# A change to a kernel

A Trainium2 kernel in raw Bass. Each change is traced through the code before it is run; then its result is given, and at the end why.

## The inputs

From the reference program:

~~~python
D_MODEL = 1024
BATCH = 1
SEQ = 512
DEPTH = 1
GRID_W = 64
CTX_LEN = 256
RET_HEADS = 4
RET_DK = 128
RET_DV = 128
RET_CHUNK = 128
GLA_HEADS = 4
GLA_DK = 64
GLA_DV = 128
GLA_RANK = 16
GLA_TAU = 16.0
GLA_CHUNK = 64
RET_WIDTH = RET_HEADS * RET_DV
GLA_WIDTH = GLA_HEADS * GLA_DV
D_MIX = RET_WIDTH + GLA_WIDTH
D_FF = 2816
N_MOD = 9
ROPE_BASE = 10000.0
EPS = 1e-6
IN_WIDTHS = (RET_HEADS * RET_DK, RET_HEADS * RET_DK, RET_WIDTH, RET_WIDTH,
             GLA_HEADS * GLA_DK, GLA_HEADS * GLA_DK, GLA_WIDTH, GLA_WIDTH, GLA_RANK, GLA_RANK)
IN_COLS = sum(IN_WIDTHS)
IN_SPLITS = tuple(int(v) for v in np.cumsum(IN_WIDTHS)[:-1])
N_ATTN_HEADS = 8
HEAD_DIM = 64
ATTN_WIDTH = N_ATTN_HEADS * HEAD_DIM
N_RG_BLOCKS = 8
RG_WIDTH = 512
RG_BLOCK = RG_WIDTH // N_RG_BLOCKS
MIX_WIDTH = ATTN_WIDTH + RG_WIDTH
IN_COLS_2 = 3 * ATTN_WIDTH + 2 * RG_WIDTH
DILATED_PATTERNS = ((128, 1), (512, 4), (2048, 16))
BAND_BLOCK = 64
ROPE_THETA = 10000.0
CONV_WIDTH = 4
RG_C = 8.0
def setup_inputs(seed=0):
    out = dict(first_inputs(seed))
    for name, value in second_inputs(seed + 1).items():
        if name != "x":
            out[name + "_2"] = value
    return out
def setup_inputs(seed=0):
    import zlib
    import numpy as np
    out = dict(_drawn_inputs(seed))
    spreads = {}
    factors = {'norm1_w': 5.843,
     'ret_norm_w': 6.61,
     'gla_norm_w': 6.976,
     'norm3_w': 6.271,
     'rg_a_b_2': 8.0,
     'rg_x_b_2': 8.0,
     'norm_cross_g_2': 8.0,
     'norm_mem_g_2': 6.988,
     'norm_mlp_g_2': 5.491}
    for name, (base, spread) in spreads.items():
        noise = np.random.default_rng([zlib.crc32(name.encode()), seed]).standard_normal(out[name].shape)
        drawn = base * np.exp(spread * noise) if base else spread * noise
        out[name] = jnp.asarray(drawn.astype(out[name].dtype))
    for name, factor in factors.items():
        out[name] = (out[name] * factor).astype(out[name].dtype)
    return out
~~~

## The kernel

This version passes the check below. Parts that the changes do not touch are left out, as marked.

~~~python
import math
from contextlib import ExitStack
import numpy as np
import concourse.bass as bass
from concourse import mybir
P = 128
D = 1024
KC = D // P
LAT, CTX = 512, 256
TOK = LAT + CTX
HALF = TOK // 2
DFF = 2816
# ... lines 13 to 18 left out
RING = 4
# ... lines 20 to 25 left out
N_FFN = sum(2 * g + KC for g in FF_GROUPS)
# ... lines 27 to 48 left out
P_WIN2 = P_FFN2 + N_FFN
P_WOUT2 = P_WIN2 + 28
P_CQ = P_WOUT2 + 8
# ... lines 52 to 54 left out
assert all(p % RING == 0 for p in (P_WIN, P_WOUT, P_FFN2, P_WIN2, P_WOUT2, P_CQ, P_CO, P_MLP, N_PANELS))
# ... lines 56 to 63 left out
WIN = [("rq", 0, 1), ("rq", 1, 1), ("rq", 2, 1), ("rq", 3, 1), ("rg", 4, 1), ("rg", 5, 1), ("rg", 6, 1), ("rg", 7, 1),
       ("rk", 8, 1), ("rk", 9, 1), ("rk", 10, 1), ("rk", 11, 1), ("rv", 12, 4), ("gv", 16, 4), ("gk", 20, 1), ("gk", 21, 1),
       ("gq", 22, 1), ("gq", 23, 1), ("gg", 24, 1), ("gg", 25, 1), ("gg", 26, 1), ("gg", 27, 1)]
WIN_ALONE = 18
WIN_CONTEXT = 16
# ... lines 69 to 75 stand in the diff
P_BUFS = 8
LAG = 3
GROUP = 4
# ... lines 79 to 83 left out
LT = LAT // P
# ... lines 85 to 94 left out
def build(nc, x_t, ctx_t, cond, ada_t, vecs, panels, lr_w, gate_w, decays, rope_grid, u_tab, level_masks, diag2, ident_h,
          ada_p, cond_t, mem_t, positions, rope_pp_h, window_bias, rg_w, out):
# ... lines 97 to 99 left out
    with ExitStack() as stack:
        KB = 1024
        origin = -(-nc.sbuf_base // 64) * 64
        def at(name, cols, offset, dt=f32, rows=P):
            return nc.alloc_sbuf_tensor_at(name, [rows, cols], dt, offset=origin + offset)
        R_RAW, R_HI, R_LO, R_XL, R_XC, R_H, R_G = 0, 16 * KB, 32 * KB, 48 * KB, 64 * KB, 72 * KB, 120 * KB
        R_TMP, R_ADA, R_VEC = 168 * KB, 180 * KB, 202 * KB
# ... lines 107 to 110 left out
        x_ctx = at("x_ctx", KC * CTX, R_XC)
        h_hi = at("h_hi", KC * TOK, R_H, f32r)
        h_lo = at("h_lo", KC * TOK, R_H + 24 * KB, f32r)
        g_hi = at("g_hi", KC * TOK, R_G, f32r)
        g_lo = at("g_lo", KC * TOK, R_G + 24 * KB, f32r)
        R_MORE = 207 * KB + 896
        g1_hi = at("g1_hi", 4 * TOK, R_G, f32r)
        g1_lo = at("g1_lo", 4 * TOK, R_G + 12 * KB, f32r)
        h32 = [at(f"h32_{kc}", TOK, R_G + (18 + 6 * (kc % 4) + 3 * (kc // 4)) * KB) for kc in range(KC)]
        t_hi = [at(f"t_hi{j}", 3 * HALF, R_G + 24 * KB + j * 4608, f32r) for j in range(4)]
        t_lo_at = [R_G + 42 * KB] + [R_MORE + j * 4608 for j in range(3)]
# ... lines 122 to 129 left out
        ada_f = [at(f"ada_f{kc}", ADA_COLS, R_H + 8 * kc * KB if kc < 6 else R_G + (24 + 8 * (kc - 6)) * KB) for kc in range(KC)]
        ada_row = at("ada_row", 512, R_G + 6 * KB)
        ada_w = at("ada_w", ADA_RING * D, R_ADA)
        cond_b = at("cond_b", 2 * D, R_ADA + 12 * KB)
        cond_s = at("cond_s", 2 * KC, R_TMP + 10 * KB)
        cond_w = at("cond_w", 32 * KC, R_TMP + 10 * KB + 128)
        ada_prod = at("ada_prod", D, R_ADA + 20 * KB, bf16)
# ... lines 137 to 147 left out
        gate_sb = [at("gate_sb_f", 256, R_VEC + 3904, rows=LR_ROWS), at("gate_sb_b", 256, R_MORE + 13824, rows=LR_ROWS)]
        ident = at("ident", P, R_VEC + 5440)
        rq = at("rq", HEADS * LAT, R_G)
        rk = at("rk", HEADS * TOK, R_G + 8 * KB)
        rg = at("rg", HEADS * LAT, R_G + 20 * KB)
        gg = at("gg", HEADS * LAT, R_G + 28 * KB)
        gf = at("gf", 2 * TOK, R_G + 36 * KB)
        gb = at("gb", 2 * TOK, R_G + 42 * KB)
        rv = at("rv", LT * 512, R_ADA)
        gv = at("gv", LT * 512, R_ADA + 8 * KB)
        gq = at("gq", 2 * LAT, R_ADA + 16 * KB)
# ... lines 159 to 163 left out
        lr_both = at("lr_both", KC * LR_ROWS, R_ADA, f32r)
        lr_parts = lr_both[:, :].rearrange("p (k c) -> p k c", c=LR_ROWS)
        lr_t = at("lr_t", TOK, R_ADA + 4 * KB, rows=LR_ROWS)
        gate_y = [at(f"gate_y{b}", TOK, R_ADA + (9 + 6 * b) * KB) for b in range(2)]
        gate_e = [at(f"gate_e{b}", TOK, R_ADA + (12 + 6 * b) * KB) for b in range(2)]
        o_hi = at("o_hi", KC * LAT, R_H, f32r)
        o_lo = at("o_lo", KC * LAT, R_H + 16 * KB, f32r)
        c_hi = at("c_hi", KC * LAT, R_G + 8 * KB, f32r)
        c_lo = at("c_lo", KC * LAT, R_G + 24 * KB, f32r)
        co_hi = at("co_hi", HEADS * LAT, R_H + 16 * KB, f32r)
        co_lo = at("co_lo", HEADS * LAT, R_H + 40 * KB, f32r)
        r_rows = at("r_rows", LAT, R_ADA)
        r_cols = at("r_cols", 2 * LT, R_VEC + 4928)
        decay_f = at("decay_f", UW + 640, R_H + 16 * KB)
        decay_b = at("decay_b", UW + 640, R_H + 40 * KB)
        s_ring = [at(f"s_ring{b}", LAT, R_H + (22 + 24 * b) * KB) for b in range(2)]
        u_sb = at("u_sb", UW, R_TMP + 8 * KB)
        o_sb = at("o_sb", LAT, R_TMP + 6 * KB)
        o_sq = at("o_sq", LAT, R_ADA + 20 * KB)
        o_pair = [o_sb, at("o_pair1", LAT, R_TMP + 10 * KB)]
        f_pair = [o_sq, at("f_pair1", LAT, R_ADA + 16 * KB)]
        ctx_x = at("ctx_x", 2 * LAT, R_H + 16 * KB)
        s_gla = at("s_gla", 2 * TILES * LAT, R_G)
        ctx_k = [at(f"ctx_k{hp}", 2 * CTX, R_G + (12 + 12 * hp) * KB) for hp in range(2)]
        q_lv = at("q_lv", 2 * LAT, R_ADA)
        k_lv = at("k_lv", 2 * LAT, R_ADA + 4 * KB)
        d_lv = at("d_lv", 4 * LAT, R_H + 32 * KB)
        cum = at("cum", 4 * LAT, R_H + 40 * KB)
# ... lines 192 to 198 left out
        aq = at("aq", 4 * LAT, R_G)
        ak = at("ak", 4 * LAT, R_G + 8 * KB)
        av = at("av", LT * 512, R_G + 16 * KB)
        ru = at("ru", 4 * LAT, R_G + 24 * KB)
        ry = at("ry", 4 * LAT, R_G + 32 * KB)
        ck = at("ck", HEADS * CTX, R_G + 40 * KB)
        cv = at("cv", 2 * 512, R_G + 44 * KB)
        cs_in = at("cs_in", 2 * LAT, R_ADA)
        pos_i = at("pos_i", LAT, R_ADA + 4 * KB, i32)
        angle = at("angle", LAT, R_ADA + 6 * KB)
        turns = at("turns", LAT, R_ADA + 8 * KB)
        cs2 = at("cs2", 2 * LAT, R_TMP + 8 * KB)
        mem_sq = at("mem_sq", KC * CTX, R_ADA + 10 * KB)
        mem_sum = at("mem_sum", CTX, R_ADA + 18 * KB)
        mem_rms = at("mem_rms", 2, R_VEC + 5088)
        r_mem = at("r_mem", CTX, R_ADA + 21 * KB)
# ... lines 215 to 225 stand in the diff
        rg_rs = [at("rg_r0", 2 * LAT, R_G + 16 * KB), at("rg_r1", 2 * LAT, R_XC)]
        rg_is = [at("rg_i0", 2 * LAT, R_G + 20 * KB), at("rg_i1", 2 * LAT, R_XC + 4 * KB)]
        rg_t = at("rg_t", 2 * LAT, R_ADA + 17 * KB)
        rg_h = at("rg_h", 2 * LAT, R_TMP)
        ps = stack.enter_context(nc.psum_tensor("ps", [P, 8 * 512], f32))
        def bank(b, n=512, c0=0):
            return ps[:, b * 512 + c0:b * 512 + c0 + n]
# ... lines 233 to 237 left out
        hi_done, lo_done, panel_done = sem("hi_done"), sem("lo_done"), sem("panel_done")
# ... lines 239 to 253 left out
        mem_loaded, pos_loaded, win2_evac, cs_arg, cs_ready, rope2_done, bias_loaded, rg_loaded, cq_evac = (
            sem(n) for n in ("mem_loaded", "pos_loaded", "win2_evac", "cs_arg", "cs_ready", "rope2_done", "bias_loaded", "rg_loaded", "cq_evac"))
        a_scores, a_max, a_exp, a_prob, a_trans, a_copied, a_values = (
            sem(n) for n in ("a_scores", "a_max", "a_exp", "a_prob", "a_trans", "a_copied", "a_values"))
        rg_conv, rg_gates, rg_sig, rg_la, rg_exp, rg_v, rg_root, rg_hid = (
            sem(n) for n in ("rg_conv", "rg_gates", "rg_sig", "rg_la", "rg_exp", "rg_v", "rg_root", "rg_hid"))
# ... lines 260 to 276 left out
        keys_ready = sem("keys_ready")
# ... lines 278 to 285 left out
        def done(p):
            return p + RING + 1
        def token_cols(T):
            return [(0, 0, LAT), (1, LAT, CTX)] if T == TOK else [(0, 0, T)]
# ... lines 290 to 297 left out
        def columns_of(buf, c0, T):
            if T == LAT:
                return buf[:, c0:c0 + T]
            return buf[:, c0:c0 + T].rearrange("p (h n) -> p h n", h=2)
        def h_at(kc, token):
            return kc * LAT + token if token < LAT else KC * LAT + kc * CTX + token - LAT
# ... lines 304 to 312 left out
        class Norm:
            def __init__(self, n, T, A, B, last=False):
                self.n, self.T, self.A, self.B, self.last = n, T, A, B, last
                self.xn0 = {2: 3, 3: 4, 4: 4, 7: 5}.get(n, n) * KC
# ... lines 317 to 320 left out
            def segs(self):
                s = [(x_lat, LAT, 0, 0)]
                return s + [(x_ctx, CTX, LAT, 1)] if self.T == TOK else s
# ... lines 324 to 378 left out
        def half_slot(buf, j):
            return buf[:, j * 512:(j + 1) * 512]
        def late_half(buf, kc):
            return buf[:, kc * TOK + HALF:(kc + 1) * TOK]
        def late_halves(buf, e):
            return buf[:, 2 * e * TOK:2 * (e + 1) * TOK].rearrange("p (k n) -> p k n", k=2)[:, :, HALF:TOK]
        def split_of(m):
            return (c_hi, c_lo) if m.n == 5 else (h_hi, h_lo)
        def outputs_of(A):
            return (o_hi, o_lo) if A is SELF else (co_hi, co_lo)
        def attention_items(heads, q, k, v, dk, keys, n0, p0, s0):
            return dict(heads=heads, q=q, k=k, v=v, dk=dk, keys=keys, n0=n0, h0=p0, s0=s0, n=heads * LT)
# ... lines 391 to 407 stand in the diff
                return 2 * j + e, it
            return divmod(n, LT)
        QK_BANKS = (5, 7)
        NORM_BANKS = (1, 3)
        V_BANKS = {"v": (0, 2, 4, 6), "cv": (2, 4), "rv": (0, 1, 2, 3, 4, 5), "gv": (6, 7, 0, 1, 2, 3)}
        FILL_BANK = 5
        WIN_BANK = {n: 2 * (first % RING) for n, (_, first, _) in enumerate(WIN)}
# ... lines 415 to 424 left out
        def _(sp):
# ... lines 426 to 453 left out
            for p in range(2 * L1_SIZES[0]):
                first_panel(p)
                for k in {3: (0, 1, 2), 5: (3, 4), 7: (5, 6)}.get(p, ()):
# ... lines 457 to 484 left out
        def _(pool):
            def gla_distances():
                for hp in range(2):
                    pool.wait_ge(cum_ready, hp + 1)
                    pool.wait_ge(panel_done, done(P_WOUT - 1))
# ... lines 490 to 544 left out
        def _(act):
# ... lines 546 to 550 left out
            def round_panel(s, turn, p_done=None):
                act.wait_ge(raw_ready[s], turn * 16)
                if p_done is not None:
                    act.wait_ge(panel_done, done(p_done))
                sl = slice(s * PANEL, (s + 1) * PANEL)
                act.activation(whi[:, sl], raw[:, sl], ACT.Copy).then_inc(hi_done, 1)
            def round_ahead(p0, i, c):
                q = p0 + c + 2
                round_panel(q % RING, i + (q // RING + 1), i * RING + (q - RING))
            def square(m, kc):
# ... lines 561 to 566 left out
                buf = act_a[:, 0:TOK] if kc == 0 else squares[kc % 2]
                for xs, n, c0, _ in m.segs():
                    ins = act.activation(buf[:, c0:c0 + n], xs[:, kc * n:(kc + 1) * n], ACT.Square)
# ... lines 570 to 590 left out
            def memory_hi():
                for kc in range(KC):
                    act.activation(h_hi[:, KC * LAT + kc * CTX:KC * LAT + (kc + 1) * CTX], x_ctx[:, kc * CTX:(kc + 1) * CTX], ACT.Copy,
                                   scale=vcol("norm_mem_g_2", kc)).then_inc(mem_hi, 1)
            def mix_root():
# ... lines 596 to 599 left out
                act.activation(r_mem[:, :], bank(5, CTX), ACT.Copy).then_inc(lat_rows, 1)
            def norm_parts(m):
                act.wait_ge(stats_ready, m.n + 1)
                act.activation(rms[:, 0:TILES], bank(4, TILES), ACT.Sqrt, bias=eps_t).then_inc(root_ready, 1)
                for j, (_, n, c0, _) in enumerate(m.segs()):
# ... lines 605 to 609 left out
                    if j == 0:
                        round_panel((P_WIN + 3) % RING, (P_WIN + 3) // RING + 1, P_WIN - 1)
# ... lines 612 to 644 left out
            def hidden_up(G):
# ... lines 646 to 648 left out
                def hidden(i, early=False):
                    for u in range(f_per):
# ... lines 651 to 661 left out
                        act.wait_ge(panel_done, done(G["p_up"] + i * RING + u * per_f))
# ... lines 663 to 673 left out
            def first_rounded(f):
                act.wait_ge(panel_done, done(2 * f))
# ... lines 676 to 686 left out
            def round_operand(m, j):
# ... lines 688 to 692 left out
                if pair_unit(m) == 0:
                    act.wait_ge(panel_done, done(p - 4 + j // 2))
                elif j < 6:
                    act.wait_ge(prod_done, 6 * (m - 1) + j + 1)
                else:
                    act.wait_ge(panel_done, done(p - 1))
# ... lines 699 to 711 left out
            def pair_products(m):
# ... lines 713 to 732 left out
                act.wait_ge(panel_done, done(pair_panel(m) + 1))
# ... lines 734 to 740 left out
            def first_layer():
                for f in range(L1_SIZES[0]):
                    first_rounded(f)
                act.wait_ge(panel_done, done(L1_DOWN[0] - 1))
# ... lines 745 to 794 left out
            def head_hi(j):
                act.wait_ge(o_scaled, j + 1)
                act.wait_ge(pv_done, 6 * HEADS)
                act.wait_ge(panel_done, done(P_WOUT - 1))
                src = rg[:, j * LAT:(j + 1) * LAT]
                act.activation(o_hi[:, j * LAT:(j + 1) * LAT], src, ACT.Copy).then_inc(ohi_done, 1)
            def gate_step(n):
# ... lines 802 to 806 left out
                elif n == 3:
                    gate_unit(3)
                    gate_unit(4)
                elif n == 5:
# ... lines 811 to 827 left out
            def round_for(p0, p1, first, n_p):
                for q in range(p0 + first + (2 if first == 0 else 3), min(p0 + first + n_p + 3, p1 + 2)):
                    round_panel(q % RING, q // RING + 1, q - RING)
            def projected(n, b):
                kind, first, n_p = WIN[n]
                if n:
                    round_for(P_WIN, P_WOUT, first, n_p)
                act.wait_ge(panel_done, done(P_WIN + first + n_p - 1))
                j = first % 4
                if kind == "rq":
                    act.activation(rq[:, j * LAT:(j + 1) * LAT], bank(b), ACT.Copy, scale=P ** -0.5).then_inc(win_evac, 1)
                elif kind in ("rk", "gk"):
                    j = first - 20 if kind == "gk" else j
                    dst = (rk if kind == "rk" else gk)[:, j * TOK:(j + 1) * TOK]
                    act.activation(dst, bank(b, TOK), ACT.Copy).then_inc(win_evac, 1)
                elif kind == "gq":
                    j = first - 22
                    act.activation(gq[:, j * LAT:(j + 1) * LAT], bank(b), ACT.Copy, scale=64 ** -0.5).then_inc(win_evac, 1)
                elif kind in ("rg", "gg"):
# ... lines 847 to 858 left out
            def input_projection():
                act.wait_ge(h_ready, H_BEFORE[2])
                act.dma_start(rope_cs[:, :], rope_grid).then_inc(rope_loaded, 16)
                for n in range(WIN_ALONE):
# ... lines 863 to 867 left out
                    if n == WIN_CONTEXT - 1:
                        act.wait_ge(u_loaded, 16)
                        act.wait_ge(lsig_ready, 1)
                        act.wait_ge(panel_done, done(P_WIN + WIN[WIN_CONTEXT - 1][1]))
# ... lines 872 to 907 left out
            def gla():
# ... lines 909 to 917 left out
                for u in range(1, TOP + 1):
# ... lines 919 to 927 left out
                    if u in (7, 8):
                        q = P_WOUT + u - 5
                        round_panel(q % RING, q // RING + 1, q - RING)
# ... lines 931 to 953 left out
            def unit_copy(hp, u):
                for m in (-1,) if u == 2 else (MASKED, TOP - 1, TOP) if u == TOP else ():
# ... lines 956 to 962 left out
                    for a in range(2):
# ... lines 964 to 966 left out
                        elif m == MASKED:
# ... lines 968 to 972 left out
                        elif m == TOP:
# ... lines 974 to 997 left out
                    act.activation(o_hi[:, j * LAT:(j + 1) * LAT], o_pair[a][:, :], ACT.Copy).then_inc(ohi_done, 1)
            def input_projection2():
# ... lines 1000 to 1005 stand in the diff
                            q = P_WIN2 + first + 3 + c
                            if step:
                                rg_step(3, step)
                            round_panel(q % RING, q // RING + 1, q - RING)
                    else:
# ... lines 1011 to 1019 stand in the diff
                    if kind == "q":
                        act.wait_ge(win2_evac, n)
                    if kind in ("q", "k"):
                        dst = {"q": aq, "k": ak}[kind]
                        act.activation(dst[:, j * LAT:(j + 1) * LAT], bank(b), ACT.Copy).then_inc(win2_evac, 1)
                    elif kind == "y":
# ... lines 1026 to 1032 stand in the diff
                        if kind == "v":
                            act.wait_ge(rg_hid, 3)
                        for t, vb in enumerate(V_BANKS[kind]):
# ... lines 1036 to 1043 left out
            def rg_step(c, step):
                rg_r, rg_i = rg_rs[c % 2], rg_is[c % 2]
                if step == 0:
                    act.wait_ge(rg_gates, c + 1)
                    if c >= 2:
                        act.wait_ge(rg_hid, c - 1)
# ... lines 1050 to 1053 left out
                    ins.then_inc(rg_sig, 1)
                elif step == 1:
                    act.wait_ge(rg_la, c + 1)
                    link(act.activation(rg_t[:, :], rg_r[:, :], ACT.Tanh))
                    act.activation(rg_r[:, :], rg_r[:, :], ACT.Exp, scale=-1.0).then_inc(rg_exp, 1)
                else:
                    act.wait_ge(rg_v, c + 1)
# ... lines 1061 to 1067 stand in the diff
                N = A["n0"] + n
                sl = N % P_BUFS
                act.wait_ge(a_max, N + 1)
                if A is CROSS:
                    act.wait_ge(a_trans, N - P_BUFS + 1)
                row = prob_row(N, A["keys"])
                src = row if A is SELF else bank(SCORE_BANKS[n % 4], A["keys"])
                it = item(A, n)[1]
                act.activation(row, src, ACT.Exp, bias=stat[:, sl:sl + 1],
                               scale=float(A["dk"]) ** -0.5 if A is SELF else r_cols[:, it:it + 1],
                               accum_out=stat[:, P_BUFS + sl:P_BUFS + sl + 1]).then_inc(a_exp, 1)
            def transposed(A, m):
# ... lines 1080 to 1086 stand in the diff
                act.wait_ge(a_values, 2 * c + 2 if A is SELF else A["h0"] + c + 1)
# ... lines 1088 to 1093 stand in the diff
                        recurrent_hi(n - 4)
                    if n >= GROUP:
                        m = n - GROUP
                        if m % 8 == 0 and m >= 16:
                            act.wait_ge(a_values, m // 4 - 2)
                        if m == 8:
                            act.wait_ge(mix_ready, SELF["s0"])
                        transposed(SELF, m)
                        if m % 8 == 5 and 8 < m < 24:
                            merged(SELF, m // 8 - 1)
                merged(SELF, HEADS - 2)
                merged(SELF, HEADS - 1)
            def cross_attention():
                for n in range(CROSS["n"] + LAG):
                    if n < CROSS["n"]:
                        exponential(CROSS, n)
                    if n >= LAG:
                        m = n - LAG
                        hd, it = item(CROSS, m)
                        if it == 0 and hd >= 2:
                            act.wait_ge(a_values, CROSS["h0"] + hd - 1)
                        transposed(CROSS, m)
                        if it == 0 and hd:
                            merged(CROSS, hd - 1)
                merged(CROSS, HEADS - 1)
            def cross_queries():
                for j in range(4):
                    q = P_CQ + j + 2
                    round_panel(q % RING, q // RING + 1, q - RING)
                    if j == 0:
                        late_root(norms[5])
                    act.wait_ge(panel_done, done(P_CQ + j))
# ... lines 1126 to 1150 left out
            for G in GROUPS[0:3]:
# ... lines 1152 to 1155 left out
                elif G["n"] == 1:
# ... lines 1157 to 1160 left out
            outputs_and_squares(P_WOUT2, norms[5])
            cross_queries()
            cross_attention()
            for c, q in enumerate(range(P_CO + 2, P_CO + 6)):
                round_panel(q % RING, q // RING + 1, q - RING)
# ... lines 1166 to 1168 left out
            round_panel(2, (P_MLP + 2) // RING + 1, P_CO + 2)
# ... lines 1170 to 1181 left out
        def _(dve):
# ... lines 1183 to 1263 left out
            def norm(m):
# ... lines 1265 to 1267 left out
                for kc in range(KC + 1):
# ... lines 1269 to 1277 left out
                    if kc > 0 and not m.last:
# ... lines 1279 to 1282 left out
                        for j, (_, n, c0, _) in enumerate(m.segs()):
                            sl = slice(m.at(k, c0), m.at(k, c0) + n)
                            src = prod[:, b + c0:b + c0 + n]
                            if m.B is None:
# ... lines 1287 to 1298 left out
            def memory_lo():
                for kc in range(KC):
                    dve.wait_ge(mem_hi, kc + 1)
                    sl, src = slice(KC * LAT + kc * CTX, KC * LAT + (kc + 1) * CTX), x_ctx[:, kc * CTX:(kc + 1) * CTX]
# ... lines 1303 to 1312 left out
            def hidden_up(G):
# ... lines 1314 to 1316 left out
                with dve.Fori(0, G["g"] // f_per) as i:
                    for u in range(f_per):
                        f = G["f0"] + i * f_per + u
                        b = (u % 2) * TOK
                        dve.wait_ge(panel_done, done(G["p_up"] + i * RING + (u + 1) * per_f - 1))
# ... lines 1322 to 1348 left out
            def first_output(f):
                dve.wait_ge(panel_done, done(2 * f + 1))
# ... lines 1351 to 1395 left out
            def first_down(n, o):
# ... lines 1397 to 1399 left out
                else:
                    dve.wait_ge(panel_done, done(q))
# ... lines 1402 to 1404 left out
                add(x_ctx[:, o * CTX:(o + 1) * CTX], bank(2 * c + 1, CTX, LAT - HALF), gates[:, o + KC:o + KC + 1]).then_inc(down_evac, 1)
# ... lines 1406 to 1481 left out
            def hidden_down(G):
                T = G["T"]
                def output(o, c):
                    dve.wait_ge(panel_done, done(G["p_down"] + o))
# ... lines 1486 to 1525 left out
            def residual(p0, o0, gate, m):
                for o in range(KC):
                    dve.wait_ge(panel_done, done(p0 + o))
# ... lines 1529 to 1587 left out
            def pair_sums(hp):
# ... lines 1589 to 1597 left out
                kf, kb = ctx_k[hp][:, 0:CTX], ctx_k[hp][:, CTX:2 * CTX]
                dve.memset(ctx_k[hp][:, CTX - 1:CTX + 1], 0.0)
                dve.memset(C[1].rearrange("p (t i) -> p t i", t=LT)[:, :, 0:1], 0.0)
                scan(kf[:, 0:CTX - 1][:, ::-1], f[:, LAT + 1:TOK][:, ::-1], CTX - 1)
                scan(kb[:, 1:CTX], b[:, LAT:TOK - 1], CTX - 1).then_inc(ctx_arg, 1)
# ... lines 1603 to 1614 left out
            def context_scaled(hp):
                q, k = gq[:, hp * LAT:(hp + 1) * LAT], gk[:, hp * TOK:(hp + 1) * TOK]
                kf, kb = ctx_k[hp][:, 0:CTX], ctx_k[hp][:, CTX:2 * CTX]
# ... lines 1618 to 1747 left out
            def input_projection2():
                def scaled_in(n):
                    dve.wait_ge(panel_done, done(P_WIN2 + n))
# ... lines 1751 to 1769 left out
                def rotate(j):
                    for step in range(4):
                        rotate_step(j, step)
# ... lines 1773 to 1787 left out
            def rotate_step(j, step):
                dst = (aq if j < 4 else ak)[:, (j % 4) * LAT:(j % 4 + 1) * LAT]
                if step == 0:
                    dve.wait_ge(win2_evac, 8 + j + 1)
                    if j:
                        dve.wait_ge(rope2_done, j)
                    link(dve.stream_shuffle(rope_tmp[:, :], dst, SWAP16))
                elif step == 1:
                    link(dve.tensor_tensor(rope_tmp[:, :], rope_tmp[:, :], cs2[:, LAT:2 * LAT], ALU.mult))
                elif step == 2:
                    link(dve.tensor_tensor(dst, dst, cs2[:, 0:LAT], ALU.mult))
# ... lines 1799 to 1815 stand in the diff
                scale = float(A["dk"]) ** -0.5
                for n in range(A["n"] + 1):
                    N = A["n0"] + n
                    if n < A["n"]:
# ... lines 1820 to 1825 left out
                        if A is SELF:
                            it = item(A, n)[1]
                            link(dve.tensor_tensor_reduce(out=row, in0=bank(SCORE_BANKS[n % 4]), in1=bias_sb[:, it * LAT:(it + 1) * LAT], scale=1.0,
# ... lines 1829 to 1831 left out
                        factor = -scale if A is SELF else r_cols[:, LT + item(A, n)[1]:LT + item(A, n)[1] + 1]
# ... lines 1833 to 1840 left out
                    if A is SELF:
                        between_items(n)
                    if A is SELF and n % 8 == 6 and n >= 16:
                        low_output(A, n // 8 - 2)
                    if A is CROSS and n % LT == LT - 1 and n >= LT:
                        low_output(A, n // LT - 1)
# ... lines 1847 to 1852 stand in the diff
                dve.tensor_tensor(lo[:, sl], bank(4 + c % 2), hi[:, sl].bitcast(f32), ALU.subtract).then_inc(mix_ready, 1)
            def rg_convolution(c):
                dve.wait_ge(win2_evac, c + 1)
# ... lines 1856 to 1861 left out
            def rg_gated(c):
                rg_r, rg_i = rg_rs[c % 2], rg_is[c % 2]
                dve.wait_ge(rg_sig, c + 1)
# ... lines 1865 to 1870 left out
            def rg_scans(c):
# ... lines 1872 to 1883 left out
                dve.tensor_tensor(ru[:, sl], rg_h[:, 0:LAT], ry[:, sl], ALU.mult).then_inc(rg_hid, 1)
                dve.wait_ge(rg_hid, c + 1)
            def recurrent_lo(c):
                dve.wait_ge(ohi_done, 8 + c + 1)
                sl = slice((4 + c) * LAT, (5 + c) * LAT)
                dve.tensor_tensor(o_lo[:, sl], ru[:, c * LAT:(c + 1) * LAT], o_hi[:, sl].bitcast(f32), ALU.subtract).then_inc(mix_ready, 1)
# ... lines 1890 to 1916 left out
            for G in GROUPS[0:3]:
# ... lines 1918 to 1924 left out
                elif G["n"] == 1:
# ... lines 1926 to 1929 left out
            attention(SELF)
            dve.wait_ge(xn_ready, 5 * KC)
            residual(P_WOUT2, L1_OUTS + 4 * KC, None, norms[5])
            token_factors(norms[5])
            attention(CROSS)
            for c in range(RING):
                dve.wait_ge(panel_done, done(P_CO + c))
# ... lines 1937 to 1953 left out
        def _(pe):
            def product3(out, lhs, rhs, first, last):
                pe.matmul(out, lhs[0], rhs[0], start=first, stop=False)
                pe.matmul(out, lhs[0], rhs[1], start=False, stop=False)
                return pe.matmul(out, lhs[1], rhs[0], start=False, stop=last)
            def panel_product(s, banks, act_hi, act_lo, cols, n_k=KC, ready=None, off=0, at_=h_at, k0=0, k1=None):
                for kc in range(k0, n_k if k1 is None else k1):
                    if ready is not None:
# ... lines 1962 to 1969 left out
            def first_pair(p0, banks, h_base, cols, at_=h_at, hi=h_hi, lo=h_lo, late=None):
                for c in range(2):
                    pe.wait_ge(lo_done, p0 + c + 1)
                for kc in range(KC):
# ... lines 1974 to 1982 left out
                    if late is not None and kc == (3 if late.n == 4 else 4):
# ... lines 1984 to 2179 left out
            def panel_rows(s, k, banks, tiles=TILES, t0=0, first=False, last=False, freed=None):
                for c in range(2):
                    for t in range(tiles):
                        if freed and first and c == 0:
# ... lines 2184 to 2186 left out
                        ins = product3(bank(banks[t]), (h_hi[:, a], h_lo[:, a]), (whi[:, w], wlo[:, w]),
                                       first and c == 0, last and c == 1)
# ... lines 2189 to 2195 left out
            def gate_step(n):
# ... lines 2197 to 2209 left out
                elif n == 3:
                    gate_unit(3)
                    gate_unit(4)
                elif n == 5:
                    gate_unit(5)
                    gate_unit(6)
                elif n == 7:
# ... lines 2217 to 2226 left out
            def project(n, b0, last_use):
                kind, first, n_p = WIN[n]
                T = TOK if kind in ("rk", "gk") else LAT
                banks = V_BANKS[kind] if kind in V_BANKS else [b0 + b for b, _, _ in token_cols(T)]
                free = max(last_use.get(b, 0) for b in (banks[0:2] if kind == "gv" else banks))
# ... lines 2232 to 2238 left out
                for c in range(n_p):
                    p = P_WIN + first + c
                    pe.wait_ge(lo_done, p + 1)
                    if kind in V_BANKS:
                        panel_rows(p % RING, 2 * c, banks, first=c == 0, last=c == n_p - 1, freed=freed if kind == "gv" else None)\
# ... lines 2244 to 2292 left out
            def gla():
                pe.wait_ge(win_evac, len(WIN))
                def unit(hp, u):
# ... lines 2296 to 2307 left out
                    elif v == -1:
                        pe.wait_ge(unit_act, 4 * hp + 1)
                    elif v < MASKED:
# ... lines 2311 to 2314 left out
                    for t in range(2 if u == -1 else LT):
                        for d in range(2 if u == -1 else 1):
                            for a in range(2):
                                r = slice(64 * a, 64 * a + 64)
                                b = unit_bank(u, a)
                                if u == -1:
                                    ins = pe.matmul(bank(b + t), ctx_k[hp][r, d * CTX + t * P:d * CTX + (t + 1) * P], (q_lv, k_lv)[d][r, 0:LAT],
                                                    start=d == 0, stop=d == 1)
                                    continue
# ... lines 2324 to 2379 left out
            def input_projection2():
                pe.wait_ge(down_evac, x_final(4) + 6)
                first_pair(P_WIN2, (0, 2), H_BEFORE[4], token_cols(LAT), late=norms[4])
                mix_spread()
                last_use = {0: 1, 2: 2}
# ... lines 2385 to 2395 stand in the diff
                        pe.wait_ge(win2_evac, free)
                    for b in banks:
                        last_use[b] = n + 1
                    for c in range(n_p):
                        p = P_WIN2 + first + c
                        pe.wait_ge(lo_done, p + 1)
                        if kind in V_BANKS:
                            t0, tiles = (0, LT) if kind == "v" else (LT, 2)
                            freed = (lambda t: pe.wait_ge(win2_evac, 13 + t)) if kind == "v" else None
                            panel_rows(p % RING, 2 * c, banks, tiles=tiles, t0=t0, first=c == 0, last=c == n_p - 1, freed=freed)\
                                .then_inc(panel_done, 1)
                        else:
                            panel_product(p % RING, b0, h_hi, h_lo, cols).then_inc(panel_done, 1)
# ... lines 2409 to 2416 stand in the diff
                    c = slice(h_at(kc, LAT), h_at(kc, LAT) + CTX)
                    for e, (wt, a) in enumerate(((whi, h_hi), (whi, h_lo), (wlo, h_hi))):
                        ins = pe.matmul(memory_bank(j), wt[:, w], a[:, c], start=kc == 0 and e == 0, stop=kc == KC - 1 and e == 2)
                ins.then_inc(panel_done, 1)
            def scores(A, n):
                hd, it = item(A, n)
                if A is SELF:
                    pe.wait_ge(rope2_done, 4 + hd // 2 + 1)
                j, r = (hd // 2, slice(64 * (hd % 2), 64 * (hd % 2) + 64)) if A is SELF else (hd, slice(0, P))
                if n >= 4:
                    pe.wait_ge(a_max if A is SELF else a_exp, A["n0"] + n - 3)
# ... lines 2428 to 2437 left out
            def self_attention():
                pe.wait_ge(win2_evac, 17)
                def values(j, t0=0, t1=LT):
                    if t0 == 0:
                        if j >= 2:
                            pe.wait_ge(mix_ready, SELF["s0"] + j - 1)
                        pe.wait_ge(a_copied, 8 * (j + 1))
                    for t in range(t0, t1):
                        for e in range(2):
                            r = slice(64 * e, 64 * e + 64)
                            v = av[:, t * 512 + (2 * j + e) * DH:t * 512 + (2 * j + e + 1) * DH]
                            ins = pe.matmul(ps[r, (4 + j % 2) * 512:(5 + j % 2) * 512], v, prob_cols(SELF, 2 * j + e)[:, t * LAT:(t + 1) * LAT],
                                            start=t == 0, stop=t == LT - 1)
                    if t1 == LT:
                        ins.then_inc(a_values, 2)
                for g in range(SELF["n"] // GROUP + 2):
# ... lines 2454 to 2467 stand in the diff
                        if g == 9:
                            recurrent_part()
                        values((g - 3) // 2)
            def recurrent_part():
                pe.wait_ge(lo_done, P_WOUT2 + 1)
                pe.wait_ge(mix_ready, SELF["s0"])
                pe.wait_ge(a_max, SELF["n"])
# ... lines 2475 to 2478 left out
            def attention_part():
                for kc in range(4):
                    pe.wait_ge(mix_ready, SELF["s0"] + kc + 1)
# ... lines 2482 to 2485 left out
            def cross_attention():
                def values(hd):
                    pe.wait_ge(mix_ready, max(CROSS["s0"] + hd - 1, CROSS["s0"]))
                    pe.wait_ge(a_copied, CROSS["n0"] + (hd + 1) * LT)
                    kt = CTX // P
                    for t in range(kt):
                        ins = pe.matmul(bank(4 + hd % 2), cv[:, t * 512 + hd * P:t * 512 + (hd + 1) * P],
                                        prob_cols(CROSS, hd)[:, t * LAT:(t + 1) * LAT], start=t == 0, stop=t == kt - 1)
# ... lines 2494 to 2503 left out
            def rg_products(c):
                pe.wait_ge(rg_loaded, 16)
                pe.wait_ge(rg_conv, c + 1)
                if c:
                    pe.wait_ge(rg_sig, c)
# ... lines 2509 to 2532 left out
            def mixed_residual():
# ... lines 2534 to 2536 left out
                residual(P_WOUT, L1_OUTS, o_hi, o_lo, KC, None, first=1)
            def residual(p0, o0, a_hi, a_lo, n_k, ready, first=0):
                with pe.Fori(first, KC // RING) as i:
# ... lines 2540 to 2563 left out
            for c in range(1, RING):
                pe.wait_ge(lo_done, P_WOUT2 + c + 1)
                panel_product(c, 2 * c, o_hi, o_lo, token_cols(LAT), at_=merged_at).then_inc(panel_done, 1)
            residual(P_WOUT2, L1_OUTS + 4 * KC, o_hi, o_lo, KC, None, first=1)
# ... lines 2568 to 2597 left out
def window_tables():
# ... lines 2599 to 2605 left out
    return {"rope_pp_h": pp, "window_bias": bias.astype(np.float32)}
def kernel(**inputs):
# ... lines 2608 to 2621 left out
    at = [0]
# ... lines 2623 to 2635 left out
    def put_rows(w, c0):
        for k in range(0, KC, 2):
            block = w[k * P:(k + 2) * P, c0:c0 + 512].reshape(2, P, 512).transpose(1, 0, 2)
            panels[at[0]] = block.reshape(P, PANEL)
            at[0] += 1
# ... lines 2641 to 2660 left out
    put_rows(w, 1024)
    put_rows(w, 2560)
# ... lines 2663 to 2668 left out
    assert at[0] == P_WIN2
    w2 = a["w_in_2"][0]
    for c0 in range(1536, 2560, P):
        put(w2, 0, KC, c0)
    for c0 in (0, 512):
        rot = w2[:, c0:c0 + 512].reshape(D, 8, DH)[:, :, rotary_order(1, 32)].reshape(D, 512)
# ... lines 2675 to 2683 stand in the diff
    for o in range(4):
        put(a["w_cq_2"][0], 0, KC, o * P)
    for o in range(0, KC, 2):
# ... lines 2687 to 2735 left out
~~~

## The check

Each version is built for the chip and then run in the instruction-level simulator with its race detector on. The run must end, and the outputs must be finite and agree with the reference within bounds. A version can fail by a data race, a semaphore race, a deadlock, NaN or inf, wrong values, a read of memory that it has not written, or a refusal by the build. The simulator fills memory that was never written with NaN and refuses most reads of bytes that still belong to an earlier tile. The race detector takes semaphore waits and drains, with what follows from them, as order. Queue order serves between TensorE's matmuls and transposes, except in the row-tile case below; on another engine it does not order a compute instruction's write after an earlier compute instruction's read, whatever the distance. It also counts as data races, when nothing orders them, two engines on one PSUM bank and 32-partition quadrant, reads included; two matmuls from different row tiles of one tiling mode into one bank and quadrant; and two Pool instructions in which different Q7 cores both read or both write the same 16 partitions, the cores being counted from each operand's start partition. A wait on an engine's compute instruction covers its earlier compute instructions. Most reads of SBUF or PSUM bytes last written under another tensor's name are refused, padding included.

## Change 1, to the kernel above

~~~diff
--- before.py
+++ after.py
@@ -69,7 +69,8 @@
 FILL = (18, 19, 20, 21)
 WIN2 = [("u", 0, 1), ("u", 1, 1), ("u", 2, 1), ("u", 3, 1), ("y", 4, 1), ("y", 5, 1), ("y", 6, 1), ("y", 7, 1),
         ("q", 8, 1), ("q", 9, 1), ("q", 10, 1), ("q", 11, 1), ("k", 12, 1), ("k", 13, 1), ("k", 14, 1), ("k", 15, 1), ("v", 16, 4),
-        ("ck", 20, 1), ("ck", 21, 1), ("ck", 22, 1), ("ck", 23, 1), ("cv", 24, 4)]
+        ("cv", 20, 4)]
+P_CK = P_WIN2 + 24
 RG_AFTER = {5: 0, 8: 1, 11: 2, 14: 3}
 RG_STEPS = {5: (0, 0), 6: (0, 1), 7: (0, 2), 8: (1, 0), 9: (1, 1), 10: (1, 2), 11: (2, 0), 12: (2, 1), 14: (2, 2), 15: (3, 0)}
 DH = 64
@@ -215,11 +216,12 @@
         r_lat = at("r_lat", LAT, R_TMP + 4 * KB)
         rope_decay = at("rope_decay", 6, R_VEC + 1376)
         rope_pp, nlsig_ctx = rope_decay[:, 0:2], rope_decay[:, 2:6]
-        bias_sb = at("bias_sb", LT * LAT, R_ADA)
+        bias_sb = at("bias_sb", LT * LAT, R_MORE)
         prob_a = at("prob_a", P_BUFS // 2 * LAT, R_ADA + 8 * KB)
         prob_b = at("prob_b", P_BUFS // 2 * LAT, R_XC)
         stat = at("stat", 3 * P_BUFS, R_ADA + 16 * KB)
-        prob_t = [at("prob_t0", 2 * LT * LAT, R_H + 32 * KB), at("prob_t1", 2 * LT * LAT, R_G + 24 * KB)]
+        prob_t = [[at("prob_t00", LT * LAT, R_H + 32 * KB), at("prob_t01", LT * LAT, R_ADA)],
+                  [at("prob_t10", LT * LAT, R_G + 24 * KB), at("prob_t11", LT * LAT, R_G + 32 * KB)]]
         uc = at("uc", 4 * LAT, R_ADA)
         rg_sb = at("rg_sb", 16 * P, R_ADA + 8 * KB)
         rg_c = at("rg_c", 8, R_ADA + 16 * KB + 64)
@@ -391,17 +393,15 @@
         SELF = attention_items(8, aq, ak, av, DH, LAT, 0, 0, 12)
         CROSS = attention_items(HEADS, aq, ck, cv, P, CTX, 8 * LT, 8, 16)
         def memory_bank(j):
-            return bank(3 + 2 * (j // 2), CTX, j % 2 * CTX)
+            return bank(5 - j // 2, CTX, j % 2 * CTX)
         def prob_row(N, n=LAT, c0=0):
             sl = N % P_BUFS
             half, sl = (prob_a, sl) if sl < P_BUFS // 2 else (prob_b, sl - P_BUFS // 2)
             return half[:, sl * LAT + c0:sl * LAT + c0 + n]
         def prob_cols(A, hd):
             if A is SELF:
-                buf, e = prob_t[hd // 2 % 2], hd % 2
-            else:
-                buf, e = prob_t[1], hd % 2
-            return buf[:, e * LT * LAT:(e + 1) * LT * LAT]
+                return prob_t[hd // 2 % 2][hd % 2]
+            return prob_t[1][hd % 2]
         def item(A, n):
             if A is SELF:
                 j, it, e = n // 8, n // 2 % LT, n % 2
@@ -1000,6 +1000,7 @@
                 act.wait_ge(mem_ready, 1)
                 act.wait_ge(cs_arg, 1)
                 act.dma_start(rg_sb[:, :], rg_w).then_inc(rg_loaded, 16)
+                act.dma_start(bias_sb[:, :], window_bias).then_inc(bias_loaded, 16)
                 for n, (kind, first, n_p) in enumerate(WIN2):
                     if kind == "v":
                         for c, step in enumerate((None, 1, None, 2)):
@@ -1011,9 +1012,6 @@
                         round_for(P_WIN2, P_WOUT2, first, n_p)
                     if n == 0:
                         mix_root()
-                    if n == 19:
-                        act.wait_ge(rg_hid, 4)
-                        act.dma_start(bias_sb[:, :], window_bias).then_inc(bias_loaded, 16)
                     act.wait_ge(panel_done, done(P_WIN2 + first + n_p - 1))
                     j = first % 4
                     b = 2 * (first % RING)
@@ -1026,7 +1024,7 @@
                         act.wait_ge(win2_evac, 4 + j + 1)
                         y = ry[:, j * LAT:(j + 1) * LAT]
                         act.activation(y, y, ACT.Gelu_apprx_tanh).then_inc(gelu_done, 1)
-                    elif kind in ("u", "ck"):
+                    elif kind == "u":
                         pass
                     else:
                         dst = av if kind == "v" else cv
@@ -1061,7 +1059,7 @@
                     act.activation(rg_t[:, :], rg_t[:, :], ACT.Sqrt).then_inc(rg_root, 1)
             def recurrent_hi(c):
                 if c == 0:
-                    act.wait_ge(panel_done, done(P_WOUT2 - 1))
+                    act.wait_ge(panel_done, done(P_CK - 1))
                     act.wait_ge(rg_hid, 4)
                 act.activation(o_hi[:, (4 + c) * LAT:(5 + c) * LAT], ru[:, c * LAT:(c + 1) * LAT], ACT.Copy).then_inc(ohi_done, 1)
             def exponential(A, n):
@@ -1080,7 +1078,7 @@
                 hd, it = item(A, m)
                 kt = A["keys"] // P
                 act.wait_ge(a_trans, A["n0"] + m + 1)
-                dst = prob_cols(A, hd).rearrange("p (j i) -> p j i", j=LT)
+                dst = prob_cols(A, hd)[:, :].rearrange("p (j i) -> p j i", j=LT)
                 act.activation(dst[:, 0:kt, it * P:(it + 1) * P], bank(2 + m % 2, kt * P).rearrange("p (j i) -> p j i", j=kt),
                                ACT.Copy).then_inc(a_copied, 1)
             def merged(A, c):
@@ -1088,6 +1086,9 @@
                 act.activation(outputs_of(A)[0][:, c * LAT:(c + 1) * LAT], bank(4 + c % 2), ACT.Copy).then_inc(ohi_done, 1)
             def self_attention():
                 for n in range(SELF["n"] + GROUP):
+                    q = {0: P_CK + 3, 8: P_WOUT2, 11: P_WOUT2 + 1}.get(n)
+                    if q:
+                        round_panel(q % RING, q // RING + 1, q - RING)
                     if n < SELF["n"]:
                         exponential(SELF, n)
                     if 4 <= n < 8:
@@ -1799,17 +1800,17 @@
                 else:
                     dve.tensor_tensor(dst, dst, rope_tmp[:, :], ALU.add).then_inc(rope2_done, 1)
             def memory_keys(j):
-                dve.wait_ge(panel_done, done(P_WIN2 + 20 + j))
+                dve.wait_ge(panel_done, done(P_CK + j))
                 dve.tensor_tensor(ck[:, j * CTX:(j + 1) * CTX], memory_bank(j), r_mem[:, :], ALU.mult).then_inc(keys_ready, 1)
             def between_items(n):
-                if n < 4:
-                    memory_keys(n)
-                elif 6 <= n < 10:
-                    recurrent_lo(n - 6)
-                elif 10 <= n < 14:
-                    rotate_step(6, n - 10)
-                elif 15 <= n < 19:
-                    rotate_step(7, n - 15)
+                if n in (3, 4, 7, 10):
+                    memory_keys((3, 4, 7, 10).index(n))
+                elif n in (5, 6, 8, 9):
+                    recurrent_lo((5, 6, 8, 9).index(n))
+                elif 11 <= n < 15:
+                    rotate_step(6, n - 11)
+                elif 16 <= n < 20:
+                    rotate_step(7, n - 16)
             def attention(A):
                 if A is SELF:
                     dve.wait_ge(bias_loaded, 16)
@@ -1847,6 +1848,8 @@
                 for c in range(2 if A is SELF else HEADS - 1, HEADS):
                     low_output(A, c)
             def low_output(A, c):
+                if A is SELF and c == 0:
+                    dve.wait_ge(panel_done, done(P_WOUT2 - 1))
                 dve.wait_ge(ohi_done, A["s0"] + c + 1)
                 sl = slice(c * LAT, (c + 1) * LAT)
                 hi, lo = outputs_of(A)
@@ -2385,11 +2388,8 @@
                 for n, (kind, first, n_p) in enumerate(WIN2[2:], 2):
                     cols = token_cols(LAT)
                     b0 = 2 * (first % RING)
-                    if kind == "ck":
+                    if kind == "cv":
                         pe.wait_ge(mem_ready, 1)
-                        pe.wait_ge(rg_sig, 4)
-                        memory_keys(first - 20)
-                        continue
                     banks = V_BANKS[kind] if kind in V_BANKS else [b0]
                     free = max(last_use.get(b, 0) for b in banks)
                     if free and kind != "v":
@@ -2409,8 +2409,10 @@
                     if n in RG_AFTER:
                         rg_products(RG_AFTER[n])
             def memory_keys(j):
-                p = P_WIN2 + 20 + j
+                p = P_CK + j
                 pe.wait_ge(lo_done, p + 1)
+                if j == 0:
+                    pe.wait_ge(rg_sig, 4)
                 s = p % RING
                 for kc in range(KC):
                     w = slice(s * PANEL + kc * P, s * PANEL + (kc + 1) * P)
@@ -2454,14 +2456,18 @@
                     if g < SELF["n"] // GROUP:
                         for n in range(GROUP * g, GROUP * (g + 1)):
                             scores(SELF, n)
+                    if g == 0:
+                        memory_keys(0)
+                        memory_keys(1)
                     if g == 1:
                         pe.wait_ge(win2_evac, 18)
-                        pe.wait_ge(keys_ready, 2)
                     if 1 <= g <= SELF["n"] // GROUP:
                         for m in range(GROUP * (g - 1), GROUP * g):
                             transposes(SELF, m)
                             if m >= SELF["n"] - GROUP:
                                 values(HEADS - 2, m - SELF["n"] + GROUP, m - SELF["n"] + GROUP + 1)
+                    if g in (1, 2):
+                        memory_keys(g + 1)
                     if g >= 3 and g % 2 and g != 7:
                         if g == 3:
                             pe.wait_ge(keys_ready, 4)
@@ -2675,9 +2681,9 @@
         for j in range(4):
             put(rot, 0, KC, j * P)
     put_rows(w2, 1024)
+    put_rows(a["w_cv_2"][0], 0)
     for c0 in range(0, 512, P):
         put(a["w_ck_2"][0], 0, KC, c0)
-    put_rows(a["w_cv_2"][0], 0)
     assert at[0] == P_WOUT2
     for o in range(KC):
         put(a["w_out_2"][0], 0, KC, o * P)
~~~

### Trace

1. Hunks in order.
 - WIN2 loses the four ck entries, cv becomes panels 20..23, and `P_CK = P_WIN2 + 24`.
 - `bias_sb` moves from R_ADA to R_MORE; `prob_t` becomes four 8 KiB buffers.
 - `memory_bank` goes from banks 3, 5 to banks 5, 4.
 - `prob_cols` returns whole tensors.
 - ACT: bias DMA issued at the start, the n == 19 block removed, `recurrent_hi` waits on P_CK-1, a `[:, :]` added, and three `round_panel` calls in self attention.
 - DVE: `memory_keys` waits on P_CK+j, `between_items` is rescheduled, and `low_output` gains a wait.
 - PE: ck leaves the projection loop; `memory_keys` calls go to g = 0 (j = 0, 1), g = 1 (j = 2), g = 2 (j = 3), and the `keys_ready` 2 wait goes away.
 - Host: cv is packed before ck.

2. Packing and counts. The WIN2 panels are 16 singles, v 16..19, cv 20..23, then ck 24..27, which meets P_WOUT2 = P_WIN2 + 28. The host order is v rows, cv rows, ck columns, so the order agrees. For evacuations, the wait values 17 after v and 18 after cv match one increment per entry of the new list. For cv, banks are (2, 4), whose last use is v with index 16, so `free` = 17; the PE waits for v's evacuation before overwriting.

3. Can the rounding stall? For cv, `round_for` has first = 20, n_p = 4: q offsets 23..26, so P_CK+2 is the last. The new calls give P_CK+3 at n = 0 (waits for P_CK-1, the last cv panel), P_WOUT2 at n = 8 (waits for P_CK) and P_WOUT2+1 at n = 11 (waits for P_CK+1). PE issues P_CK and P_CK+1 in g = 0, before anything that needs exponential 8. P_CK+3 is needed at g = 2 and was rounded at n = 0. No cycle appears.

4. Do the new addresses collide? `bias_sb` is 4 * 512 * 4 = 8192 bytes at R_MORE. The printed users there are t_lo pieces of the first layer and `gate_sb_b` from +13824, so the gate table is clear, and the t_lo readers belong to a layer finished long before. `prob_t01` takes R_ADA..+8 KiB, ending where `prob_a` starts. It lies on `uc`. Its first writer is `transposed(SELF, 1)`, after `recurrent_hi(0)`, which waits `rg_hid` 4. That settles `uc`.

5. Do the late key products still find their operands? They read the context parts: h_hi at R_H+16..24 KiB, h_lo at R_H+40..48 KiB. `prob_t00` occupies R_H+32..40 KiB, clear of both. `recurrent_lo` writes o_lo from R_H+24 to +32 KiB, latent h_lo, behind `done(P_CK - 1)` through `ohi_done`. `low_output(SELF, 0)` writes R_H+16 KiB, but first waits `done(P_WOUT2 - 1)`, the last ck panel. Those overwrites are all held back.

6. Rotation. rotate 6 ends at DVE n = 14 and is needed by `scores(16)` (`rope2_done` 7); rotate 7 ends at 19, needed by `scores(24)`. DVE n = 14 needs only scores from g = 3. Progress holds.

7. PSUM for keys, second pair first. j = 2 and j = 3 both use bank 4 (columns 0..255 and 256..511). PE does j = 2 at the end of g = 1, after waiting `win2_evac` 18, so cv's tile in bank 4 has been read. DVE reads j = 2 at n = 7. PE does j = 3 at the end of g = 2, after `scores(8..11)` and `transposes(4..7)`. `scores(11)` waits `a_max` 8. The transpose of item 7 needs a normalised row; the DVE loop running to `A["n"] + 1` suggests that row is finished in iteration 8, after the n = 7 read. The body of `transposes` and the DVE middle lines are left out, so this pair is only probably ordered. DVE reads j = 3 at n = 10; PE's next bank 4 use is `values(0)` at g = 3 behind `keys_ready` 4.

8. First pair. j = 0 and j = 1 both give `bank(5 - j // 2, CTX, j % 2 * CTX)` = bank 5, columns 0..255 and 256..511, all 128 partitions. PE after `scores(0..3)`:
 `memory_keys(0)` then `memory_keys(1)`. The second waits only `lo_done` P_CK+2; its panel P_CK+1 was rounded during the projection, and no wait on `keys_ready` stands between.
 DVE at n = 3: `dve.wait_ge(panel_done, done(P_CK + 0))`, then a `tensor_tensor` reading bank 5. Can this read meet PE's j = 1 matmuls?

9. Look for an order from j = 1 to the read. At n = 3, DVE needs the scores of items 0..3, all issued before `memory_keys(0)`. `panel_done` at done(P_CK) is reached by j = 0's last matmul; j = 1 raises it to done(P_CK+1), which DVE awaits only at n = 4. The ACT results DVE can need by n = 3 (exponentials up to item 3) come after ACT's wait for `done(P_CK - 1)`, earlier still. So nothing printed makes the j = 1 writes finish first.

10. Look for the reverse order, the read before j = 1. PE would have to wait on something DVE raised after its n = 3 read. The printed waits are `lo_done` for P_CK+1, and `rg_sig` only for j = 0. The raising lines for `lo_done` are left out, but the printed DVE attention iteration shows no rounding work after n = 3 that PE could be waiting on, and if it did, the DVE wait for j = 1 at n = 4 would matter too. The first `keys_ready` wait is at g = 3.

11. What protected the earlier version: both halves of each bank were written before `scores(0)`, so the scores' semaphore covered all key products before DVE's first read. Moving the products behind the scores removes that cover. In the Trainium skill's PSUM page, a TensorE write and a VectorE read on one bank and quadrant collide even with disjoint columns; the check counts this pair as a data race.

12. Other bank 5 neighbours: the r_mem read by ACT precedes its `win2_evac` increments, and `rg_sig` 4 covers the gate products. `values(1)` is behind `keys_ready` 4. These hold.

13. Weighing: layout, panel numbering, rounding and operand lifetimes hold as far as printed. The fault is the bank 5 pair: PE's j = 1 products against DVE's read of j = 0 at n = 3, unordered on every schedule. The values would be right in columns 0..255 without a collision, so the expected report is a race, not a wrong number or a stall.

Verdict before the run: it fails with a data race (chance of passing: 7 in 100).

### Result

The version failed with a data race.

~~~text
PsumBankConflict: PSUM bank conflict (core 0): DVE READ(ps) and the earlier PE WRITE(ps) both use PSUM bank 5, partitions 0-31, and nothing orders them: the earlier instruction is PE instruction #6680 and engine DVE is only synchronized with PE instructions through #6656.
Prior Instruction I-14032 :  PE Matmult out=[dt.float32@ps_set+2816:[[4096, 128], [1, 256]]] in=[dt.float32r@h_hi_54_set+5888:[[6144, 128], [1, 256]], dt.float32r@wlo_51_set+1920:[[4096, 128], [1, 128]]] start_tensor_calc=False stop_tensor_calc=True tile_size=(128, 128) tile_position=(0, 0)  update:S[panel_done]++1
Current Instruction I-6286 : DVE TensorTensor wait:S[panel_done]>=201 out=[dt.float32@ck_170_set:[[1024, 128], [1, 256]]] in=[dt.float32@ps_set+2560:[[4096, 128], [1, 256]], dt.float32@r_mem_180_set:[[256, 128], [1, 256]]] op=AluOpType.mult  update:S[keys_ready]++1
~~~

## Trying a fix

Steps 8 to 11 found it. PE #6680 writes `ps_set+2816`, bank 5 from column 256, the last of the 24 products of j = 1. DVE reads +2560, j = 0, behind `panel_done` 201, which covers PE only to #6656. The read has to wait for j = 1's panel; step 7's pair gets an explicit `keys_ready` wait.

~~~diff
--- before.py
+++ after.py
@@ -1801,5 +1801,5 @@
                     dve.tensor_tensor(dst, dst, rope_tmp[:, :], ALU.add).then_inc(rope2_done, 1)
             def memory_keys(j):
-                dve.wait_ge(panel_done, done(P_CK + j))
+                dve.wait_ge(panel_done, done(P_CK + max(j, 1)))
                 dve.tensor_tensor(ck[:, j * CTX:(j + 1) * CTX], memory_bank(j), r_mem[:, :], ALU.mult).then_inc(keys_ready, 1)
             def between_items(n):
@@ -2414,4 +2414,6 @@
                 if j == 0:
                     pe.wait_ge(rg_sig, 4)
+                if j == 3:
+                    pe.wait_ge(keys_ready, 3)
                 s = p % RING
                 for kc in range(KC):
~~~

DVE's first key read now follows both bank 5 products, which PE issues in g = 0 without needing DVE's item 3 to finish. The `keys_ready` 3 wait puts the j = 2 read before the j = 3 products; DVE raises it at n = 7, needing only g = 1 work, so no cycle appears. No count or space changes. The remaining risk is a second fault hidden by this one, in left-out users of R_MORE or of the banks. Chance of passing: 80 in 100.

The patched version passed the check.

The pass confirms that waiting for both bank 5 products cures the fault in the simulator; the patched version was not run on a chip. The rest of the change stays. DVE now holds its n = 3 read until j = 1's products end, the overlap that was the race. The `keys_ready` 3 wait was not run alone, so its need is unproven; the lines that may already order that pair are left out.

## Why change 1 failed

The deciding rule is in the Trainium skill's PSUM page and in the check: a TensorE write and a VectorE read on one bank and quadrant need an order, disjoint columns included. Before the change the same form of wait was enough, because all key products preceded `scores(0)` in the PE queue and the score semaphores covered them. A chip that overlaps the two raises `PSUM_COLLISION` and may return wrong data.

The trace in hindsight. The forecast was right. Steps 8 and 9 decided it, naming the bank, both column halves, the n = 3 read and the wait that stops at j = 0. Step 11 named the cover that was lost. Step 10 rested on left-out lines that raise `lo_done`, and the message settles that doubt, since it says that nothing orders the two. Step 7 held the second pair to be only probably ordered, from the left-out body of `transposes`; no run settles it, because the patched version adds an explicit wait there. Step 4's claim about the old readers of R_MORE also rested on unseen lines; the pass of the patched version, which keeps that placement, supports it for the simulator.

To carry over. When matmuls, or reads of their results, move past a wait that covered them, check every pair of accesses by two engines to one PSUM bank and 32-partition quadrant, whatever their columns. Here either the read of the first half waits for the write of the second half, or that write waits for the read.
